# A change to a kernel

A Trainium2 kernel in Tile for eight cores. Each change is traced through the code before it is run; then its result is given, and at the end why.

## The reference

~~~python
import jax, jax.numpy as jnp
from jax import lax
import numpy as np
D_MODEL = 1024
BATCH = 1
SEQ = 128
DEPTH = 2
DEC_BATCH = 1
DEC_SEQ = 1024
PAST_LEN = 128
GRID_W = 64
EXPAND = 2
D_INNER = EXPAND * D_MODEL
N_MIXERS = 2
N_FGROUPS = 8
FG_DIM = D_INNER // N_FGROUPS
N_LRU_HEADS = 8
LRU_HEAD_DIM = D_INNER // N_LRU_HEADS
LRU_C = 8.0
CONV_W = 4
CONV_LEFT = 2
EPS = 1e-6
POS_BASE = 10000.0
kernel_name = "hybrid_fnet_rglru_diffusion_step"
def _rmsnorm(x, g):
    xf = x.astype(jnp.float32)
    y = xf * lax.rsqrt(jnp.mean(xf * xf, axis=-1, keepdims=True) + EPS)
    return (y * g.astype(jnp.float32)).astype(x.dtype)
def _ada(cond, w_ada, b_ada):
    m = jax.nn.silu(cond) @ w_ada + b_ada
    shift, scale, gate = jnp.split(m, 3, axis=-1)
    return shift[..., None, :], scale[..., None, :], gate[..., None, :]
def _grid_pos_embed(n_tokens, dim, dtype):
    rows = n_tokens // GRID_W
    r = jnp.broadcast_to(jnp.arange(rows, dtype=jnp.float32)[:, None], (rows, GRID_W)).reshape(-1)
    col = jnp.broadcast_to(jnp.arange(GRID_W, dtype=jnp.float32)[None, :], (rows, GRID_W)).reshape(-1)
    quarter = dim // 4
    omega = 1.0 / (POS_BASE ** (jnp.arange(quarter, dtype=jnp.float32) / quarter))
    er = r[:, None] * omega
    ec = col[:, None] * omega
    return jnp.concatenate([jnp.sin(er), jnp.cos(er), jnp.sin(ec), jnp.cos(ec)], axis=-1).astype(dtype)
def _fourier_mix(u, w_fmix, b_fmix):
    B, S, _ = u.shape
    ug = u.astype(jnp.float32).reshape(B, S, N_FGROUPS, FG_DIM)
    f = jnp.real(jnp.fft.fft2(ug, axes=(1, 3), norm="ortho")).astype(u.dtype)
    y = jnp.einsum("bsgi,gij->bsgj", f, w_fmix).reshape(B, S, D_INNER)
    return y + b_fmix
def _centred_dwconv(u, w, b):
    S = u.shape[1]
    up = jnp.pad(u, ((0, 0), (CONV_LEFT, CONV_W - 1 - CONV_LEFT), (0, 0)))
    out = b
    for k in range(CONV_W):
        out = out + up[:, k:k + S] * w[k]
    return out
def _blockdiag(u, w, b):
    B, S, _ = u.shape
    y = jnp.einsum("bshi,hij->bshj", u.reshape(B, S, N_LRU_HEADS, LRU_HEAD_DIM), w)
    return y.reshape(B, S, D_INNER) + b
def _lin_combine(e1, e2):
    a1, b1 = e1
    a2, b2 = e2
    return a1 * a2, a2 * b1 + b2
def _rglru_dir(u, w_r, b_r, w_i, b_i, lam, h0, reverse):
    S = u.shape[1]
    f32 = jnp.float32
    r = jax.nn.sigmoid(_blockdiag(u, w_r.astype(f32), b_r.astype(f32)))
    i = jax.nn.sigmoid(_blockdiag(u, w_i.astype(f32), b_i.astype(f32)))
    log_a = -LRU_C * r * jax.nn.softplus(-lam.astype(f32))
    a = jnp.exp(log_a)
    bterm = jnp.sqrt(-jnp.expm1(2.0 * log_a)) * (i * u)
    first = S - 1 if reverse else 0
    last = 0 if reverse else S - 1
    bterm = bterm.at[:, first].add(a[:, first] * h0)
    _, h = lax.associative_scan(_lin_combine, (a, bterm), reverse=reverse, axis=1)
    return h, h[:, last]
def _layer(x, cond, p, kind, h0):
    norm_g, w_ada, b_ada, w_in, w_out = p["norm_g"], p["w_ada"], p["b_ada"], p["w_in"], p["w_out"]
    shift, scale, gate = _ada(cond, w_ada, b_ada)
    h = _rmsnorm(x, norm_g) * (1.0 + scale) + shift
    uz = h @ w_in
    u, z = jnp.split(uz, 2, axis=-1)
    state = None
    if kind == 0:
        y = _fourier_mix(u, p["w_fmix"], p["b_fmix"])
    else:
        uc = _centred_dwconv(u, p["conv_w"], p["conv_b"]).astype(jnp.float32)
        yf, hf = _rglru_dir(uc, p["w_rgate"][0], p["b_rgate"][0], p["w_igate"][0], p["b_igate"][0], p["lam"][0], h0[:, 0], False)
        yb, hb = _rglru_dir(uc, p["w_rgate"][1], p["b_rgate"][1], p["w_igate"][1], p["b_igate"][1], p["lam"][1], h0[:, 1], True)
        y = (yf + yb).astype(x.dtype)
        state = jnp.stack([hf, hb], axis=1)
    out = (y * jax.nn.silu(z)) @ w_out
    return x + gate * out, state
def setup_float32(seed: int = 0) -> dict:
    key = jax.random.key(0)
    ks = iter(jax.random.split(key, 40))
    nrm = lambda shape, s: jax.random.normal(next(ks), shape, jnp.float32) * s
    D, DI = D_MODEL, D_INNER
    def lam_init():
        u = jax.random.uniform(next(ks), (2, DI), jnp.float32, 0.9, 0.999)
        p = u ** (1.0 / LRU_C)
        return jnp.log(p) - jnp.log1p(-p)
    return {
        "x_prompt": nrm((BATCH, SEQ, D), 1.0),
        "x_sample": nrm((DEC_BATCH, DEC_SEQ, D), 1.0),
        "state_lru_1": nrm((DEC_BATCH, 2, DI), 0.5),
        "c": nrm((DEC_BATCH, D), 1.0),
        "c_ctx": nrm((D,), 1.0),
        "norm_g_0": 1.0 + nrm((D,), 0.02),
        "w_ada_0": nrm((D, 3 * D), 0.5 * D ** -0.5),
        "b_ada_0": nrm((3 * D,), 0.02),
        "w_in_0": nrm((D, 2 * DI), D ** -0.5),
        "w_fmix_0": nrm((N_FGROUPS, FG_DIM, FG_DIM), FG_DIM ** -0.5),
        "b_fmix_0": nrm((DI,), 0.02),
        "w_out_0": nrm((DI, D), DI ** -0.5),
        "norm_g_1": 1.0 + nrm((D,), 0.02),
        "w_ada_1": nrm((D, 3 * D), 0.5 * D ** -0.5),
        "b_ada_1": nrm((3 * D,), 0.02),
        "w_in_1": nrm((D, 2 * DI), D ** -0.5),
        "conv_w_1": nrm((CONV_W, DI), CONV_W ** -0.5),
        "conv_b_1": nrm((DI,), 0.02),
        "w_rgate_1": nrm((2, N_LRU_HEADS, LRU_HEAD_DIM, LRU_HEAD_DIM), LRU_HEAD_DIM ** -0.5),
        "b_rgate_1": nrm((2, DI), 0.02),
        "w_igate_1": nrm((2, N_LRU_HEADS, LRU_HEAD_DIM, LRU_HEAD_DIM), LRU_HEAD_DIM ** -0.5),
        "b_igate_1": nrm((2, DI), 0.02),
        "lam_1": lam_init(),
        "w_out_1": nrm((DI, D), DI ** -0.5),
        "final_g": 1.0 + nrm((D,), 0.02),
    }
def reference_float32(x_prompt, x_sample, state_lru_1, c, c_ctx,
              norm_g_0, w_ada_0, b_ada_0, w_in_0, w_fmix_0, b_fmix_0, w_out_0,
              norm_g_1, w_ada_1, b_ada_1, w_in_1, conv_w_1, conv_b_1,
              w_rgate_1, b_rgate_1, w_igate_1, b_igate_1, lam_1, w_out_1,
              final_g):
    layer_params = [
        {"norm_g": norm_g_0, "w_ada": w_ada_0, "b_ada": b_ada_0, "w_in": w_in_0,
         "w_fmix": w_fmix_0, "b_fmix": b_fmix_0, "w_out": w_out_0},
        {"norm_g": norm_g_1, "w_ada": w_ada_1, "b_ada": b_ada_1, "w_in": w_in_1,
         "conv_w": conv_w_1, "conv_b": conv_b_1, "w_rgate": w_rgate_1, "b_rgate": b_rgate_1,
         "w_igate": w_igate_1, "b_igate": b_igate_1, "lam": lam_1, "w_out": w_out_1},
    ]
    cached_states = {1: state_lru_1}
    xc = x_prompt
    new_states = {}
    zero_h = jnp.zeros((x_prompt.shape[0], 2, D_INNER), jnp.float32)
    for i in range(DEPTH):
        kind = i % N_MIXERS
        xc, st = _layer(xc, c_ctx, layer_params[i], kind, zero_h)
        if kind == 1:
            new_states[i] = st
    y_prompt = _rmsnorm(xc, final_g)
    new_state_lru_1 = new_states[1].astype(x_prompt.dtype)
    xs = x_sample + _grid_pos_embed(x_sample.shape[1], D_MODEL, x_sample.dtype)[None]
    dummy_h = jnp.zeros((x_sample.shape[0], 2, D_INNER), jnp.float32)
    for i in range(DEPTH):
        kind = i % N_MIXERS
        h0 = cached_states[i].astype(jnp.float32) if kind == 1 else dummy_h
        xs, _ = _layer(xs, c, layer_params[i], kind, h0)
    y_sample = _rmsnorm(xs, final_g)
    return (y_prompt, y_sample, new_state_lru_1)
_drawn_inputs = setup_float32
def setup_float32(seed=0):
    import zlib
    import numpy as np
    out = dict(_drawn_inputs(seed))
    spreads = {}
    factors = {'state_lru_1': 3.401,
     'norm_g_0': 8.0,
     'b_ada_0': 4.91,
     'b_fmix_0': 8.0,
     'norm_g_1': 3.249,
     'b_rgate_1': 8.0,
     'b_igate_1': 7.177,
     'final_g': 2.837}
    for name, (base, spread) in spreads.items():
        noise = np.random.default_rng([zlib.crc32(name.encode()), seed]).standard_normal(out[name].shape)
        drawn = base * np.exp(spread * noise) if base else spread * noise
        out[name] = __import__('jax').numpy.asarray(drawn.astype(out[name].dtype))
    for name, factor in factors.items():
        out[name] = (out[name] * factor).astype(out[name].dtype)
    return out
def setup_inputs():
    return {k: jnp.asarray(v).astype(jnp.bfloat16) for k, v in setup_float32(0).items()}
def reference(**inputs):
    out = reference_float32(**{k: v.astype(jnp.float32) for k, v in inputs.items()})
    return jax.tree.map(lambda v: v.astype(jnp.bfloat16), out)
~~~

## The kernel

This version passes the check below. Parts that the changes do not touch are left out, as marked.

~~~python
import numpy as np
import ml_dtypes
from contextlib import ExitStack
import concourse.bass as bass
import concourse.tile as tile
from concourse import mybir
from concourse.kernels.custom_comms.operand import get_peer_info
from concourse.libnrt import ArmIdentity
BF = mybir.dt.bfloat16
F32 = mybir.dt.float32
ACT = mybir.ActivationFunctionType
ALU = mybir.AluOpType
RG = [list(range(8))]
C8 = ("core_a", "core_b", "hbm")
EPS = 1e-6
def input_shard_spec():
    return {
        "x_prompt": (None, C8, None),
        "x_sample": (None, C8, None),
        "state_lru_1": (None, None, C8),
        "w_ada_0": (None, C8),
        "b_ada_0": (C8,),
# ... lines 23 to 59 left out
def _arms():
    arms = [ArmIdentity(k, n=512) for k in range(512)]
    return {(a.node_id_4, a.logical): a for a in arms}
def kernel(tc, ins, outs):
    nc = tc.nc
    T = {k: nc.inline_tensor(v, name="tab_" + k) for k, v in _tables().items()}
    dep = mybir.DependencyInfo(mybir.DependencyClass.Sync, mybir.DependencyReason.DATA)
    ET = mybir.EngineType
    with ExitStack() as top:
        sb = top.enter_context(tc.sbuf_pool(name="sb", bufs=1))
        wb = top.enter_context(tc.sbuf_pool(name="wb", bufs=2))
        PP = {}
        pstack = top.enter_context(ExitStack())
        def psum_phase(n, **bufs):
            pstack.close()
            PP.clear()
            for k, b in bufs.items():
                PP[k] = pstack.enter_context(tc.psum_pool(name=f"{k}{n}", bufs=b, reuse_waits="tile"))
        psum_phase(0, bk=8)
        l0 = ExitStack()
        cur = [l0.enter_context(tc.sbuf_pool(name="l0", bufs=1)), l0.enter_context(tc.sbuf_pool(name="w0", bufs=2))]
        def big():
            return PP["big"].tile([128, 1536], F32, name="big")
        def bank(dt=F32):
            return PP["bk"].tile([128, 512 if dt == F32 else 1024], dt, name="bk")
        def banks(n=3):
            return [bank() for _ in range(n)]
        def S(shape, dt, name):
            return sb.tile(shape, dt, name=name)
        def L(shape, dt, name):
            return cur[0].tile(shape, dt, name=name)
        def W(shape, dt, name, **kw):
            return cur[1].tile(shape, dt, name=name, **kw)
        def off(c):
            return 512 * (c // 3) + 144 * (c % 3)
        BANKS = ((0, 3), (3, 3), (6, 2))
        mall = [S([128, 24, 2], F32, f"mall{i}") for i in range(2)]
        HC = ((0, 1), (1, 2), (2, 4), (4, 6), (6, 8))
# ... lines 98 to 103 left out
        def xchg(dst, src, gather):
            sem = sems.pop(0)
            if gather:
                kw = dict(repeat="R p f -> S p R f")
            else:
                kw = dict(rearrange="R p S f -> S p R f")
            inc = cc.remote_dma_broadcast_einops(dst, src, remote_sem=sem, **kw)
            cc.wait_inc(sem, inc, acquire=[dst])
            return cc.last_trigger
        def after(d, t):
            tc.add_manual_dep(d.ins, t.ins.name, dep, reason="order")
            return d
        V_ = nc.vector
        A_ = nc.scalar
        mm = nc.tensor.matmul
        ld = nc.sync.dma_start
        def r128(ap):
            return ap.rearrange("(a p) -> a p", p=128)
        def kp(ap):
            return ap.rearrange("(k p) n -> p k n", p=128)
# ... lines 124 to 132 left out
        for r0, ap in ((0, r128(ins["c"][0, :])), (8, r128(ins["c_ctx"][:]))):
# ... lines 134 to 150 left out
        def memset(shape, dt, name, v):
            t = S(shape, dt, name)
            nc.gpsimd.memset(t[:], v)
            return t
# ... lines 155 to 157 left out
        def preload(name):
            A_.preload_act_table_set(name)
# ... lines 160 to 163 left out
        def transp_rows(src, n, name):
            ps = bank(BF)
            nc.tensor.transpose(ps[:, 0:n], src[0:n, :], idb[0:n, 0:n])
            o = S([128, n], F32, name)
            V_.tensor_copy(o[:], ps[:, 0:n])
            return o
# ... lines 170 to 190 left out
        scv = scT[:].rearrange("p (j k) -> p k j", j=2)
        def ada(i, bias):
            ps = bank()
            for t in range(3):
                for k in range(8):
                    mm(ps[:, 2 * t:2 * t + 2], lhsT=wada[i][:, k, 128 * t:128 * t + 128], rhs=scv[:, k, :],
                       start=k == 0, stop=k == 7)
            mo = S([128, 3, 2], F32, f"mo{i}")
            last = V_.tensor_tensor(mo[:], ps[:, 0:6].rearrange("p (t j) -> p t j", j=2),
                             bias.unsqueeze(2).broadcast_to([128, 3, 2]), ALU.add)
            xchg(mall[i][:].rearrange("p (r t) j -> p r (t j)", r=8), mo[:].rearrange("p t j -> p (t j)"), True)
            return last
        def gscale(i, g):
            gs = S([128, 8, 2], F32, f"gs{i}")
            V_.scalar_tensor_tensor(gs[:], mall[i][:, 8:16, :], 1.0, g.unsqueeze(2).broadcast_to([128, 8, 2]), ALU.add, ALU.mult)
            return gs
        xn = L([128, 1024], BF, "xn")
        xpn = L([16, 1024], BF, "xpn")
        pA2 = transp_rows(prA2, 11, "pA2")
        xT = [S([128, 8, 144], F32, f"xT{i}") for i in range(2)]
        pxT = [bank() for _ in range(2)]
        def res_t(c0, c1):
            for c in range(c0, c1):
                nc.tensor.transpose(pxT[c // 4][:, 128 * (c % 4):128 * (c % 4) + 128], xpos[:, 128 * c:128 * c + 128], idf[:])
        def res_copy(copy, h):
            copy(xT[0][:, 4 * h:4 * h + 4, 16:144], pxT[h][:].rearrange("p (c s) -> p c s", c=4))
        res_t(0, 6)
        res_copy(V_.tensor_copy, 0)
# ... lines 219 to 221 left out
        V_.tensor_scalar(xn[:, hv[0]], xpos[:, hv[0]], ss[:, 0:1], None, ALU.mult)
        A_.activation(xpn[:], xp[:], ACT.Copy, scale=ss[0:16, 2:3])
        V_.tensor_scalar(xn[:, hv[1]], xpos[:, hv[1]], ss[:, 0:1], None, ALU.mult)
        h0 = L([128, 8, 144], BF, "h0")
        pts = [bank(BF) for _ in range(4)]
        ptp = bank(BF)
        AB = L([128, 2, 512], BF, "AB")
        pab = [bank() for _ in range(3)][0:3:2]
        def xn_t(h):
            for c in range(4 * h, 4 * h + 4):
                nc.tensor.transpose(pts[c // 2][:, 128 * (c % 2):128 * (c % 2) + 128], xn[:, 128 * c:128 * c + 128], idb[:])
# ... lines 233 to 236 left out
        for h in range(2):
            for ab in range(2):
                for k in range(2):
                    mm(pab[h][:, 256 * ab:256 * ab + 256],
                       lhsT=chan[:, k, 256 * ab + 128 * h:256 * ab + 128 * h + 128], rhs=wfm[:, k, :], start=k == 0, stop=k == 1)
        gs0 = gscale(0, pA2[:, 3:11])
        sh0 = mall[0][:, 0:8, :]
        hp = L([128, 8, 16], F32, "hp")
        def mod(c):
            src = pts[c // 2][:, 128 * (c % 2):128 * (c % 2) + 128]
            if c // 2 % 2:
                V_.tensor_scalar(h0[:, c, 16:144], src, gs0[:, c, 0:1], sh0[:, c, 0:1], ALU.mult, ALU.add)
            else:
                A_.activation(h0[:, c, 16:144], src, ACT.Identity, bias=sh0[:, c, 0:1], scale=gs0[:, c, 0:1])
        mod(2)
        V_.tensor_tensor(hp[:], ptp[:, 0:128].rearrange("p (c s) -> p c s", c=8), gs0[:, :, 1:2].broadcast_to([128, 8, 16]), ALU.mult)
        V_.tensor_tensor(h0[:, :, 0:16], hp[:], sh0[:, :, 1:2].broadcast_to([128, 8, 16]), ALU.add)
        htr = []
        for i, (c0, c1) in enumerate(HC):
            for c in range(c0, c1):
                if c != 2:
                    mod(c)
            htr.append(xchg(hall[i][:].rearrange("p r k f -> p r (k f)"), h0[:, c0:c1, :].rearrange("p k f -> p (k f)"), True))
        res_copy(V_.tensor_copy, 1)
        preload("silu_and_others")
        for it in range(2):
            V_.tensor_copy(AB[:, it, :], pab[it][:])
        ps = bank(BF)
        for c in range(8):
            nc.tensor.transpose(ps[:, 16 * c:16 * c + 16], xp[:, 128 * c:128 * c + 128], idb[0:16, 0:16])
        V_.tensor_copy(xT[0][:, :, 0:16], ps[:, 0:128].rearrange("p (c s) -> p c s", c=8))
        def dtp(nm):
            return ins[nm][:, :].rearrange("d (t p) -> (d t) p", p=128)
        small = [(prB, 0, r128(ins["b_ada_1"][:])), (prB, 3, r128(ins["b_fmix_0"][:])), (prB, 5, r128(ins["norm_g_1"][:])),
                 (prC, 0, r128(ins["conv_b_1"][:])), (prC, 2, dtp("conv_w_1")),
                 (prC, 10, dtp("b_rgate_1")), (prC, 14, dtp("b_igate_1")), (prC, 18, dtp("lam_1")),
                 (prC, 22, ins["state_lru_1"][0, :, :].rearrange("d (t p) -> (d t) p", p=128))]
        def ld_small(n):
            for _ in range(n):
                dst, r0, ap = small.pop(0)
                ld(dst[r0:r0 + ap.shape[0], :], ap)
        after(ld(wz0[:], w0[:, :, bass.ds(pid * 256 + 2048, 256)]), htr[3])
        cst = L([128, 2, 1025], BF, "cst")
# ... lines 280 to 287 left out
        wo0 = wb.tile([128, 16, 1024], BF, name="w32")
        wo_src = ins["w_out_0"][:, :].rearrange("(ct p) n -> p ct n", p=128)
        for g in range(4):
            ld(wo0[:, 4 * g:4 * g + 4, :], wo_src[:, 4 * g:4 * g + 4, :])
            if g < 3:
                ld_small(2 if g < 2 else 1)
        w1 = kp(ins["w_in_1"][:, :])
        wu1 = wb.tile([128, 8, 2048], BF, name="w32")
        def mm_h(ps, w, t, k, start, stop):
            q = next(i for i, (c0, c1) in enumerate(HC) if c0 <= k < c1)
            kk = k - HC[q][0]
            for hf in range(2):
                mm(ps[hf][:], lhsT=w[:, k, 128 * t:128 * t + 128], rhs=hall[q][:, 4 * hf:4 * hf + 4, kk, 16:144], start=start, stop=stop)
            mm(ps[2][:, 0:128], lhsT=w[:, k, 128 * t:128 * t + 128], rhs=hall[q][:, :, kk, 0:16], start=start, stop=stop)
        up = [banks(), banks()]
        for c0, c1 in HC:
            for t in range(2):
# ... lines 305 to 308 left out
        UF = [L([128, 4, 256], BF, f"UF{t}") for t in range(2)]
        Uo = [L([128, 513], BF, f"Uo{t}") for t in range(2)]
        for t in range(2):
            nc.gpsimd.memset(uT[t][:, 1024:1025], 0.0)
            A_.copy(uT[t][:, 512:1024], up[t][1][:])
            V_.tensor_copy(uT[t][:, 0:512], up[t][0][:])
            A_.copy(uT[t][:, 1025:1153], up[t][2][:, 0:128])
            rev = uT[t][:, 513:1025][:, ::-1]
            V_.tensor_tensor(Ue[t][:, 0:512], uT[t][:, 0:512], rev, ALU.add)
            V_.tensor_tensor(Uo[t][:], uT[t][:, 0:513], uT[t][:, 512:1025][:, ::-1], ALU.subtract)
            nc.gpsimd.tensor_copy(Ue[t][:, 512:513], uT[t][:, 512:513])
            for i, (U, op) in enumerate(((Ue, ALU.add), (Ue, ALU.subtract), (Uo, ALU.subtract), (Uo, ALU.add))):
                V_.tensor_tensor(UF[t][:, i, :], U[t][:, 0:256], U[t][:, 257:513][:, ::-1], op)
        g0 = []
        def zgate(t):
            zp = banks()
            for k in range(8):
                mm_h(zp, wz0, t, k, k == 0, k == 7)
            g = W([128, 1152], BF, name="g0")
            A_.activation(g[:, 1024:1152], zp[2][:, 0:128], ACT.Silu)
            for hf in range(2):
                A_.activation(g[:, 512 * hf:512 * hf + 512], zp[hf][:], ACT.Silu)
            g0.append(g)
        zgate(0)
        V = L([128, 4, 512], BF, "V")
        for m in range(4):
            ps = bank()
            eo, mm_ = divmod(m, 2)
            for par in range(2):
                for t in range(2):
                    mm(ps[:, 256 * par:256 * par + 256], lhsT=UF[t][:, 2 * eo + par, 128 * mm_:128 * mm_ + 128],
                       rhs=AB[:, t, 256 * eo:256 * eo + 256], start=t == 0, stop=t == 1)
            if m == 3:
                A_.copy(V[:, m, :], ps[:])
            else:
                V_.tensor_copy(V[:, m, :], ps[:])
        v5 = L([1, 512], BF, "v5")
        ps = bank()
        for eo, U in ((0, Ue), (1, Uo)):
            for t in range(2):
                mm(ps[0:1, 256 * eo:256 * eo + 256], lhsT=U[t][:, 256:257], rhs=AB[:, t, 256 * eo:256 * eo + 256],
                   start=t == 0, stop=t == 1)
        V_.tensor_copy(v5[:], ps[0:1, :])
        Vp = L([128, 512], BF, "Vp")
        ps = bank()
        for t in range(2):
            mm(ps[:], lhsT=uT[t][:, 1025:1153], rhs=AB[:, t, :], start=t == 0, stop=t == 1)
        A_.copy(Vp[:], ps[:])
        pB = transp_rows(prB, 13, "pB")
# ... lines 358 to 360 left out
        for t in range(2):
# ... lines 362 to 364 left out
            bf_ = pB[:, 3 + t:4 + t]
            pp, fq, fp = banks()
            mm(pp[:, 0:128], lhsT=Vp[:, 128 * t:128 * t + 128], rhs=prt[:, 0:128], start=True, stop=False)
            mm(pp[:, 0:128], lhsT=Vp[:, 256 + 128 * t:384 + 128 * t], rhs=prt[:, 128:256], start=False, stop=True)
            ve = v5[0:1, 128 * t:128 * t + 128]
            vo = v5[0:1, 256 + 128 * t:384 + 128 * t]
            def vs(m, par):
                return V[:, m, 256 * par + 128 * t:256 * par + 128 * t + 128]
            for m in range(2):
                mm(pp[:, 128:129], lhsT=vs(m, 0), rhs=cst[:, m, 512:513], start=m == 0, stop=False)
            mm(pp[:, 128:129], lhsT=ve, rhs=alt[0:1, 0:1], start=False, stop=True)
            for par in range(2):
                o = fq[:, 256 * par:256 * par + 256]
                for m in range(2):
                    mm(o, lhsT=vs(2 + m, par), rhs=cst[:, m, 513 + 256 * par:769 + 256 * par], start=m == 0, stop=m == 1 and par == 0)
                if par:
                    mm(o, lhsT=vo, rhs=alt[0:1, :], start=False, stop=True)
            for par in range(2):
                o = fp[:, 256 * par:256 * par + 256]
                for m in range(2):
                    mm(o, lhsT=vs(m, par), rhs=cst[:, m, 256 * par:256 * par + 256], start=m == 0, stop=m == 1 and par == 1)
                if not par:
                    mm(o, lhsT=ve, rhs=alt[0:1, :], start=False, stop=True)
            def nat(ap):
                return ap.rearrange("p (j two) -> p two j", two=2)
            def par_(ap):
                return ap.rearrange("p (two j) -> p two j", two=2)
            Pb = W([128, 512], BF, name="Pb")
            Qs = W([128, 512], BF, name="Qs")
            Y = W([128, 1024], BF, name="Y0")
            V_.scalar_tensor_tensor(y0s[t][:, :, 0:16], pp[:, 0:128].rearrange("p (r s) -> p r s", r=8), bf_,
                                    g[:, 1024:1152].rearrange("p (r s) -> p r s", r=8), ALU.add, ALU.mult)
            V_.tensor_scalar(Y[:, 512:513], pp[:, 128:129], bf_, None, ALU.add)
            V_.tensor_copy(nat(Qs[:]), par_(fq[:]))
            A_.activation(nat(Pb[:]), par_(fp[:]), ACT.Identity, bias=bf_)
            V_.tensor_tensor(Y[:, 0:512], Pb[:, 0:512], Qs[:], ALU.subtract)
            V_.tensor_tensor(Y[:, 513:1024][:, ::-1], Pb[:, 1:512], Qs[:, 1:512], ALU.add)
            muls.append(V_.tensor_tensor(y0s[t][:, :, 16:144], Y[:].rearrange("p (r s) -> p r s", r=8),
                             g[:, 0:1024].rearrange("p (r s) -> p r s", r=8), ALU.mult))
            xchg(y0a[t][:], y0s[t][:], False)
        for t, k0, k1, c0, c1 in ((0, 0, 2, 0, 2048), (0, 2, 3, 0, 2048), (0, 3, 4, 0, 1024), (1, 3, 4, 1024, 2048), (1, 4, 6, 0, 2048), (1, 6, 8, 0, 2048)):
            after(ld(wu1[:, k0:k1, c0:c1], w1[:, k0:k1, c0:c1]), muls[t])
        wr = [[None, None], [None, None]]
        for gi, nm in enumerate(("w_rgate_1", "w_igate_1")):
            for d in range(2):
                w = S([128, 2, 256], BF, f"wg{gi}{d}")
                ld(w[:], kp(ins[nm][d, 0, :, :]))
                wr[gi][d] = w
        pC = transp_rows(prC, 26, "pC")
        def lam_consts():
            lam = pC[:, 18:22]
            e1 = S([128, 4], F32, "e1")
            A_.activation(e1[:], lam, ACT.Abs)
            A_.activation(e1[:], e1[:], ACT.Exp, scale=-1.0)
            A_.activation(e1[:], e1[:], ACT.Ln, bias=1.0)
            sp = S([128, 4], F32, "sp")
            V_.tensor_scalar(sp[:], lam, -1.0, 0.0, ALU.mult, ALU.max)
            V_.tensor_tensor(sp[:], sp[:], e1[:], ALU.add)
            sp4n = S([128, 4], F32, "sp4n")
            sp2 = S([128, 4], F32, "sp2")
            V_.tensor_scalar(sp4n[:], sp[:], -4.0, None, ALU.mult)
            V_.tensor_scalar(sp2[:], sp[:], 2.0, None, ALU.mult)
            bh = S([128, 8], F32, "bh")
            V_.tensor_scalar(bh[:], pC[:, 10:18], 0.5, None, ALU.mult)
            diag = S([128, 8, 128], BF, "diag")
            for i in range(8):
                V_.tensor_scalar(diag[:, i, :], idb[:], pC[:, 2 + i:3 + i], None, ALU.mult)
            return sp4n, sp2, bh, diag
        def out_mm(wo, ya, ps, t, b):
            c0, n = BANKS[b]
            for c in range(c0, c0 + n):
                for r in range(8):
                    mm(ps[b][:, 144 * (c - c0):144 * (c - c0) + 144], lhsT=wo[:, 2 * r + t, 128 * c:128 * c + 128], rhs=ya[:, r, :],
                       start=t == 0 and r == 0 and c == c0, stop=t == 1 and r == 7 and c == c0 + n - 1)
        def out_evac(ps, gate, xin, xout, b):
            c0, n = BANKS[b]
            for c in range(c0, c0 + n):
                o = ps[b][:, 144 * (c - c0):144 * (c - c0) + 144]
                V_.scalar_tensor_tensor(xout[:, c, 16:144], o[:, 16:144], gate[:, c, 0:1], xin[:, c, 16:144], ALU.mult, ALU.add)
                V_.scalar_tensor_tensor(xout[:, c, 0:16], o[:, 0:16], gate[:, c, 1:2], xin[:, c, 0:16], ALU.mult, ALU.add)
        po = banks()
        for b in range(3):
            out_mm(wo0, y0a[0], po, 0, b)
        preload("natural_log_exp_and_others")
        sp4n, sp2, bh, diag = lam_consts()
        gs1 = gscale(1, pB[:, 5:13])
        for b in range(3):
# ... lines 452 to 457 left out
        R = S([128, 146], F32, "R")
        nc.gpsimd.memset(R[:, 144:146], 1.0)
        V_.tensor_copy(xg[:, :, 144:146], sh1)
        for b, (c0, n) in enumerate(BANKS):
            out_evac(po, mall[0][:, 16:24, :], xT[0], xT[1], b)
            A_.activation(sq[:, c0:c0 + n, :], xT[1][:, c0:c0 + n, :], ACT.Square)
            for j, sl, w in ((0, slice(16, 144), 128), (1, slice(0, 16), 16)):
                V_.tensor_tensor(xg[:, c0:c0 + n, sl], xT[1][:, c0:c0 + n, sl],
                                 gs1[:, c0:c0 + n, j:j + 1].broadcast_to([128, n, w]), ALU.mult)
        es.close()
        l0.close()
        cur[0] = top.enter_context(tc.sbuf_pool(name="l1", bufs=1, reuse_waits="tile"))
        cur[1] = top.enter_context(tc.sbuf_pool(name="w1", bufs=2, reuse_waits="tile"))
        u1a = [L([128, 8, 146], BF, f"u1a{t}") for t in range(2)]
        y1a = [L([128, 8, 144], BF, f"y1a{t}") for t in range(2)]
# ... lines 473 to 476 left out
        sems = list(cc.sems)
        cats = [L([128, 1158], BF, f"cat{t}") for t in range(2)]
        for t in range(2):
            for c0, c1 in ((0, 2), (1026, 1029), (1157, 1158)):
                nc.gpsimd.memset(cats[t][:, c0:c1], 0.0)
        ubs = [L([128, 2], F32, f"ub{t}") for t in range(2)]
        def cat_part(eng, t, r0, r1, j):
            c0, w, src = (2, 128, u1a[t][:, r0:r1, 16:144]) if j == 0 else (1029, 16, u1a[t][:, r0:r1, 0:16])
            dst = cats[t][:, c0 + w * r0:c0 + w * r1].rearrange("p (r s) -> p r s", r=r1 - r0)
            if eng is A_:
                A_.activation(dst, src, ACT.Identity, bias=ubs[t][:, j:j + 1])
            else:
                V_.tensor_scalar(dst, src, ubs[t][:, j:j + 1], None, ALU.add)
        u1s = [L([128, 8, 146], BF, f"u1s{t}") for t in range(2)]
        g1 = [L([128, 8, 144], BF, f"g1{t}") for t in range(2)]
        trigs = []
        for t in range(2):
            ps = banks()
            def u_mm(r, k):
                b = r // 3
                c0, n = BANKS[b]
                mm(ps[b][:, 146 * (r - c0):146 * (r - c0) + 146], lhsT=wu1[:, k, 256 * r + 128 * t:256 * r + 128 * t + 128],
                   rhs=xg[:, k, :], start=k == 0 and r == c0, stop=k == 7 and r == c0 + n - 1)
            if t == 0:
                pss = bank()
                for k in range(8):
                    for r in range(8):
                        u_mm(r, k)
                    for c in {5: range(6), 7: range(6, 8)}.get(k, ()):
                        mm(pss[:, 0:144], lhsT=ones[:], rhs=sq[:, c, :], start=c == 0, stop=c == 7)
                A_.activation(R[:, 0:144], pss[:, 0:144], ACT.Ln, bias=epst[:], scale=1.0 / 1024)
                A_.activation(R[:, 0:144], R[:, 0:144], ACT.Exp, scale=-0.5)
                preload("exp_and_others")
            else:
                for r in range(8):
                    for k in range(8):
                        u_mm(r, k)
            for b, (c0, n) in enumerate(BANKS):
                if t and b == 2:
                    A_.copy(ubs[0][:], u1a[0][:, 0, 144:146])
                    cat_part(A_, 0, 0, 3, 0)
                    cat_part(V_, 0, 3, 8, 0)
                    cat_part(A_, 0, 0, 8, 1)
                V_.tensor_tensor(u1s[t][:, c0:c0 + n, :], ps[b][:, 0:146 * n].rearrange("p (r s) -> p r s", r=n),
                                 R[:].unsqueeze(1).broadcast_to([128, n, 146]), ALU.mult)
            trigs.append(xchg(u1a[t][:], u1s[t][:], False))
        wz1 = wb.tile([128, 8, 2048], BF, name="w32")
        for g in range(4):
            after(ld(wz1[:, :, 512 * g:512 * g + 512], w1[:, :, 2048 + 512 * g:2560 + 512 * g]), trigs[1])
        gB = S([128, 1024], BF, "gB")
        after(ld(gB[:], ins["final_g"][:].partition_broadcast(128)), trigs[1])
        wo1 = wb.tile([128, 16, 1024], BF, name="w32")
        wo1_src = ins["w_out_1"][:, :].rearrange("(ct p) n -> p ct n", p=128)
        for g in range(4):
            after(ld(wo1[:, 4 * g:4 * g + 4, :], wo1_src[:, 4 * g:4 * g + 4, :]), trigs[1])
        uc = [L([128, 1152], BF, f"uc{t}") for t in range(2)]
        def gate_mm(gi, d, jt):
            ps = big()
            for k in range(2):
                for o0, n in ((0, 512), (512, 512), (1024, 128)):
                    mm(ps[:, o0:o0 + n], lhsT=wr[gi][d][:, k, 128 * jt:128 * jt + 128], rhs=uc[k][:, o0:o0 + n],
                       start=k == 0, stop=k == 1)
            return ps
        V_.tensor_copy(ubs[1][:], u1a[1][:, 0, 144:146])
        for r0, r1, j in ((0, 5, 0), (5, 8, 0), (0, 8, 1)):
            cat_part(V_, 1, r0, r1, j)
        psum_phase(1, bk=5, big=1)
        for t in range(2):
            ps = banks()
            b_ = pC[:, t:t + 1]
            for j, (o0, n, i0) in enumerate(((0, 512, 0), (512, 512, 512), (1024, 128, 1027))):
                for k in range(4):
                    mm(ps[j][:, 0:n], lhsT=diag[:, 2 * k + t, :], rhs=cats[t][:, i0 + k:i0 + k + n], start=k == 0, stop=k == 3)
                if j == 1:
                    V_.tensor_scalar(uc[t][:, o0:o0 + n], ps[j][:, 0:n], b_, None, ALU.add)
                else:
                    A_.activation(uc[t][:, o0:o0 + n], ps[j][:, 0:n], ACT.Identity, bias=b_)
        first = gate_mm(0, 0, 0)
        psum_phase(2, bk=2, big=2)
        xn1 = W([128, 1152], F32, name="a", bufs=4)[:].rearrange("p (c s) -> p c s", c=8)
        nc.gpsimd.tensor_tensor(xn1, xg[:, :, 0:144], R[:, 0:144].unsqueeze(1).broadcast_to([128, 8, 144]), ALU.mult)
        for j, sl, w in ((0, slice(16, 144), 128), (1, slice(0, 16), 16)):
            nc.gpsimd.tensor_tensor(h1[:, :, sl], xn1[:, :, sl], sh1[:, :, j:j + 1].broadcast_to([128, 8, w]), ALU.add)
        def z_mm(t, b, ps, dep_on=None):
            c0, n = BANKS[b]
            for r in range(c0, c0 + n):
                for k in range(8):
                    m = mm(ps[:, 144 * (r - c0):144 * (r - c0) + 144], lhsT=wz1[:, k, (2 * r + t) * 128:(2 * r + t) * 128 + 128],
                           rhs=h1[:, k, :], start=k == 0 and r == c0, stop=k == 7 and r == c0 + n - 1)
                    if dep_on is not None:
                        after(m, dep_on)
                        dep_on = None
        def g1v(t, b):
            c0, n = BANKS[b]
            return g1[t][:, c0:c0 + n, :].rearrange("p r s -> p (r s)")
        st = S([128, 4], F32, "st")
        y1s = [L([128, 8, 144], BF, f"y1s{t}") for t in range(2)]
        un = {}
        yd = {}
        def gates(jt, d):
            x = 2 * d + jt
            rp = gate_mm(0, d, jt) if (jt, d) != (0, 0) else first
            a = W([128, 1152], F32, name="a", bufs=4)
            A_.activation(a[:], rp[:, 0:1152], ACT.Tanh, bias=bh[:, x:x + 1], scale=0.5)
            ip = gate_mm(1, d, jt)
            ti = W([128, 1152], BF, name="ti")
            A_.activation(ti[:], ip[:, 0:1152], ACT.Tanh, bias=bh[:, 4 + x:5 + x], scale=0.5)
            q = W([128, 1152], BF, name="q", bufs=3)
            last = A_.activation(q[:], a[:], ACT.Tanh, bias=sp2[:, x:x + 1], scale=sp2[:, x:x + 1])
            A_.activation(a[:], a[:], ACT.Exp, bias=sp4n[:, x:x + 1], scale=sp4n[:, x:x + 1])
            iu = W([128, 1152], BF, name="iu", bufs=3)
            un[jt, d] = (a, q, iu, ti)
            return last
        def gated_in(jt, d):
            a, q, iu, ti = un[jt, d]
            V_.tensor_scalar(ti[:], ti[:], 1.0, None, ALU.add)
            V_.tensor_tensor(iu[:], ti[:], uc[jt][:], ALU.mult)
            V_.scalar_tensor_tensor(iu[:], a[:], 1.0, iu[:], ALU.add, ALU.mult)
        def root(jt, d):
            q = un[jt, d][1]
            A_.activation(q[:], q[:], ACT.Sqrt, scale=0.25)
        def times(eng, jt, d):
            _, q, iu, _ = un[jt, d]
            eng.tensor_tensor(iu[:], iu[:], q[:], ALU.mult)
        def scan(jt, d):
            x = 2 * d + jt
            a, q, iu, _ = un[jt, d]
            y = W([128, 1152], BF, name=f"y{d}", bufs=2 - d)
            init = pC[:, 22 + x:23 + x]
            def rv(z, s0, e0):
                return z[:, s0:e0][:, ::-1] if d else z[:, s0:e0]
            V_.tensor_tensor_scan(rv(y, 0, 1024), rv(a, 0, 1024), rv(iu, 0, 1024), init, ALU.mult, ALU.add)
            V_.tensor_tensor_scan(rv(y, 1024, 1152), rv(a, 1024, 1152), rv(iu, 1024, 1152), 0.0, ALU.mult, ALU.add)
            e = 1024 if d else 1151
            (A_.copy if jt else nc.gpsimd.tensor_copy)(st[:, x:x + 1], y[:, e:e + 1])
            yd[jt, d] = y
        def y_out(jt):
            for s0, s1, o0, o1 in ((0, 1024, 16, 144), (1024, 1152, 0, 16)):
                (V_ if jt else nc.gpsimd).tensor_tensor(y1s[jt][:, :, o0:o1], yd[jt, 0][:, s0:s1].rearrange("p (r s) -> p r s", r=8),
                                 yd[jt, 1][:, s0:s1].rearrange("p (r s) -> p r s", r=8), ALU.add)
            xchg(y1a[jt][:], y1s[jt][:], False)
        yz = []
        def gated(t):
            o = L([128, 8, 144], BF, f"yz{t}")
            if t:
                V_.tensor_tensor(o[:], y1a[t][:], g1[t][:], ALU.mult)
            else:
                for r0 in (0, 4):
                    nc.gpsimd.tensor_tensor(o[:, r0:r0 + 4, :], y1a[t][:, r0:r0 + 4, :], g1[t][:, r0:r0 + 4, :], ALU.mult)
            yz.append(o)
        xrow = xT[0][:].rearrange("p c s -> p (c s)")[:, 0:1024]
        gateB = S([128, 1024], F32, "gateB")
        dg = W([128, 1152], F32, name="a", bufs=4)[:, 0:1024].rearrange("p (c s) -> p c s", c=8)
        nc.gpsimd.tensor_tensor(dg, idf[:].unsqueeze(1).broadcast_to([128, 8, 128]),
                                gate1[:, :, 0:1].broadcast_to([128, 8, 128]), ALU.mult)
        def rows(dst, f):
            for h in range(2):
                ps = bank()
                for c in range(4):
                    f(ps[:, 128 * c:128 * c + 128], 4 * h + c)
                V_.tensor_copy(dst[:, 512 * h:512 * h + 512], ps[:])
        gates(0, 0)
        rows(xrow, lambda o, c: nc.tensor.transpose(o, xT[1][:, c, 16:144], idf[:]))
        gated_in(0, 0)
        gates(0, 1)
        rows(gateB, lambda o, c: mm(o, lhsT=onesf[:], rhs=dg[:, c, :], start=True, stop=True))
        gated_in(0, 1)
        gates(1, 0)
        for b in range(3):
            ps = bank()
            z_mm(0, b, ps)
            V_.tensor_copy(g1v(0, b), ps[:, 0:144 * BANKS[b][1]])
        gated_in(1, 0)
        for jt, d in ((0, 0), (0, 1), (1, 0)):
            root(jt, d)
        times(V_, 0, 0)
        times(nc.gpsimd, 0, 1)
        times(nc.gpsimd, 1, 0)
        scan(0, 0)
        scan(0, 1)
        y_out(0)
        late = gates(1, 1)
        root(1, 1)
        for r0 in (0, 4):
            A_.activation(g1[0][:, r0:r0 + 4, :], g1[0][:, r0:r0 + 4, :], ACT.Silu)
        for b in range(3):
            ps = bank() if b < 2 else big()
            z_mm(1, b, ps, late if b == 0 else None)
            A_.activation(g1v(1, b), ps[:, 0:144 * BANKS[b][1]], ACT.Silu)
        preload("natural_log_exp_and_others")
        scan(1, 0)
        gated_in(1, 1)
        times(V_, 1, 1)
        gated(0)
        scan(1, 1)
        y_out(1)
        xchg(sta[:], st[:], True)
        psum_phase(3, bk=8)
        pr_ = [bank() for _ in range(5)]
        pc_ = bank()
        RC = ((0, 256), (256, 512), (512, 768), (768, 896), (896, 1024))
        def out_row(t, q, r0=0, r1=8):
            n0, n1 = RC[q]
            for r in range(r0, r1):
                mm(pr_[q][:, 0:n1 - n0], lhsT=yz[t][:, r, 16:144], rhs=wo1[:, 2 * r + t, n0:n1],
                   start=t == 0 and r == 0, stop=t == 1 and r == 7)
        def out_col(t):
            for c in range(8):
                for r in range(8):
                    mm(pc_[:, 16 * c:16 * c + 16], lhsT=wo1[:, 2 * r + t, 128 * c:128 * c + 128], rhs=yz[t][:, r, 0:16],
                       start=t == 0 and r == 0 and c == 0, stop=t == 1 and r == 7 and c == 7)
        for r0 in (0, 4):
            for q in range(5):
                out_row(0, q, r0, r0 + 4)
        gated(1)
        xf = W([128, 1152], F32, name="a", bufs=4)[:, 0:1024]
        xq = W([128, 1152], BF, name="q", bufs=3)[:, 0:1024]
        xw = W([128, 1152], BF, name="iu", bufs=3)[:, 0:1024]
        sq = W([128, 1152], BF, name="ti")[:, 0:1024]
        acc = S([128, 5], F32, "acc")
        rr = S([128, 2], F32, "rr")
        fs = W([128, 1152], BF, name="y0")[:, 0:1024]
        fp_ = W([128, 1152], BF, name="y1", bufs=1)[0:16, 0:1024]
        for q in range(5):
            sl = slice(*RC[q])
            out_row(1, q)
            V_.tensor_tensor(xf[:, sl], pr_[q][:, 0:RC[q][1] - RC[q][0]], gateB[:, sl], ALU.mult)
            V_.tensor_tensor(xq[:, sl], xf[:, sl], xrow[:, sl], ALU.add)
            A_.activation(sq[:, sl], xq[:, sl], ACT.Square, accum_out=acc[:, q:q + 1])
            nc.gpsimd.tensor_tensor(xw[:, sl], xq[:, sl], gB[:, sl], ALU.mult)
        V_.tensor_reduce(rr[:, 1:2], acc[:, 0:4], mybir.AxisListType.X, ALU.add)
        V_.tensor_scalar(rr[:, 1:2], rr[:, 1:2], 1.0 / 1024, EPS, ALU.mult, ALU.add)
        A_.activation(rr[:, 0:1], acc[:, 4:5], ACT.Ln, bias=rr[:, 1:2], scale=1.0 / 1024)
        A_.activation(rr[:, 0:1], rr[:, 0:1], ACT.Exp, scale=-0.5)
        for hh in range(2):
            V_.tensor_scalar(fs[:, 512 * hh:512 * hh + 512], xw[:, 512 * hh:512 * hh + 512], rr[:, 0:1], None, ALU.mult)
        def prompt_out():
# ... lines 714 to 717 left out
            V_.tensor_tensor(xp1[:, 0], pc_[:, 0:128].rearrange("p (c s) -> p c s", c=8),
                             gate1[:, :, 1:2].broadcast_to([128, 8, 16]), ALU.mult)
            V_.tensor_tensor(xpb[:, 0], xp1[:, 0], xT[1][:, :, 0:16], ALU.add)
            A_.activation(xpb[:, 1], xpb[:, 0], ACT.Square)
            pn = bank(BF)
            for c in range(8):
                nc.tensor.transpose(pn[0:16, 128 * c:128 * c + 128], xpb[:, 0, c, :], idb[:])
            ps = bank()
            for c in range(8):
                mm(ps[0:16, 0:1], lhsT=xpb[:, 1, c, :], rhs=ones[:, 0:1], start=c == 0, stop=c == 7)
            rp_ = S([16, 1], F32, "rp_")
            A_.activation(rp_[:], ps[0:16, 0:1], ACT.Ln, bias=epst[0:16, :], scale=1.0 / 1024)
            A_.activation(rp_[:], rp_[:], ACT.Exp, scale=-0.5)
            V_.scalar_tensor_tensor(fp_, pn[0:16, :], rp_[:], gB[0:16, :], ALU.mult, ALU.mult)
        by = _arms()
# ... lines 733 to 755 left out
        V_.tensor_copy(stp[:], sta[:].rearrange("p r (d t) -> p d r t", d=2))
        ps, = banks(1)
        nc.tensor.transpose(ps[0:32, 0:128], stp[:].rearrange("p d r t -> p (d r t)"), idf[:])
        sto = S([32, 128], BF, "sto")
# ... lines 760 to 764 left out
~~~

## The check

Each version is built for the chip and then run in the instruction-level simulator with its race detector on. The run must end, and the outputs must be finite and agree with the reference within bounds. A version can fail by a data race, a semaphore race, a deadlock, NaN or inf, wrong values, a read of memory that it has not written, or a refusal by the build. The simulator fills memory that was never written with NaN and refuses most reads of bytes that still belong to an earlier tile. Tile gives a tile its slot at its first write; tiles of one tag take their slots in the order in which the code first writes them, while other ready work may be reordered; a deadlock over slots is found when the kernel is built.

## Change 1, to the kernel above

~~~diff
--- before.py
+++ after.py
@@ -572,6 +572,8 @@
         st = S([128, 4], F32, "st")
         y1s = [L([128, 8, 144], BF, f"y1s{t}") for t in range(2)]
         un = {}
+        halfs = S([128, 1], F32, "halfs")
+        nc.gpsimd.memset(halfs[:], 0.5)
         yd = {}
         def gates(jt, d):
             x = 2 * d + jt
@@ -594,7 +596,7 @@
             V_.scalar_tensor_tensor(iu[:], a[:], 1.0, iu[:], ALU.add, ALU.mult)
         def root(jt, d):
             q = un[jt, d][1]
-            A_.activation(q[:], q[:], ACT.Sqrt, scale=0.25)
+            (nc.gpsimd.tensor_tensor(q[:], q[:], halfs[:].broadcast_to([128, 1152]), ALU.pow) if jt == 0 and d == 0 else A_.activation(q[:], q[:], ACT.Sqrt, scale=0.25))
         def times(eng, jt, d):
             _, q, iu, _ = un[jt, d]
             eng.tensor_tensor(iu[:], iu[:], q[:], ALU.mult)
~~~

### Trace

1. Hunk one: a new tile `halfs`, shape [128, 1], F32, own tag in pool `sb` (bufs=1), filled with 0.5 by `nc.gpsimd.memset`. It adds one word of payload per partition. Hunk two: `root(jt, d)` branches. For (0, 0) GpSimd runs `tensor_tensor(q[:], q[:], halfs[:].broadcast_to([128, 1152]), ALU.pow)` in place on the BF tile `q`; otherwise the old `ACT.Sqrt, scale=0.25` remains. No PSUM bank, semaphore number or tag rotation changes.

2. Who writes `halfs` before it is read? `nc.gpsimd.memset(halfs[:], 0.5)` covers all 128 partitions, under that name, and nothing else writes it. The first reader is `root(0, 0)`, also on GpSimd. The Trainium skill's GPSIMD page warns that consecutive Pool instructions are no barrier between Q7 cores; here core k reads only partitions 16k to 16k+15, which it wrote itself, and Tile records the RAW dependency on the tile in any case. Initialisation is closed by the memset line.

3. Are the operands legal for GpSimd? `q` comes from `W([128, 1152], BF, name="q", bufs=3)` and `halfs` from `S(...)`, both SBUF, so the ban on PSUM is not touched. Shapes are [128, 1152] on output and both inputs, the second with step 0. Mixed BF and F32 inputs also occur in `nc.gpsimd.tensor_tensor(xn1, xg..., R...)`, if `xg` is BF, but its declaration is in a left-out stretch. Whether the builder takes `ALU.pow` in a GpSimd `tensor_tensor` is something the Trainium skill does not say; no printed line refuses it. This remains a residual risk.

4. Ordering of `q` for (0, 0): written by ScalarE `last = A_.activation(q[:], a[:], ACT.Tanh, ...)`, then read and written by the GpSimd pow, then read by `times(V_, 0, 0)` on VectorE. All three go through the tile handle stored in `un[0, 0]`, so Tile draws ACT to Pool to DVE waits. The in-place access uses identical element order for input and output. Slots of tag `q`: first writes in the order (0,0), (0,1), (1,0) fill 3 slots; (1,1) reuses the first only after `times(V_, 0, 0)`, which does not depend on (1,1). No cycle appears.

5. Neighbours on GpSimd: after the pow come `times(nc.gpsimd, 0, 1)` and `times(nc.gpsimd, 1, 0)`, whose roots stay on ScalarE. The pow waits only for a ScalarE tanh issued long before. No wait returns to it from later work, so the queue cannot close a loop.

6. Domain of the pow: can the base be negative? `sp` is softplus(-lam), positive, and `q = tanh(sp2*t + sp2)` with t in [-1, 1] gives an argument of at least 0 apart from rounding. At t = -1 the fused scale and bias give exactly 0, and 0 to the power 0.5 is 0. NaN is not produced by the base.

7. Does the pow compute what the removed activation computed? An ACTIVATE computes func(scale * in + bias), per the Trainium skill's ScalarE page, so the old line gives sqrt(0.25 q) = 0.5 sqrt(q). The new one gives q to the power 0.5 = sqrt(q). The ratio is 2. At q = 0.16 the old value is 0.2, the new one 0.4.

8. Is the factor taken up elsewhere? Follow the algebra. `bh` and `scale=0.5` make ti = tanh(x/2), so i = (1 + ti)/2. `gated_in` forms `ti + 1`, times `uc`, times `a + 1`: that is 2·i·u·(1 + a). With log_a = -4 sp (1 + t), q = tanh(-log_a/2) = (1 - a)/(1 + a), so sqrt(1 - a²) = (1 + a) sqrt(q). The reference term needs the product halved, and the 0.25 under the root supplied that half. `times(V_, 0, 0)` is a plain multiply and `gated_in` is unchanged. Nothing restores it: `iu` for (0, 0) is doubled.

9. Where does it surface? `scan(0, 0)` feeds the doubled `iu`. Over the prompt columns 1024 to 1151 the initial value is 0.0 and the recurrence is linear, so `y[:, 1151:1152]` comes out at twice its value. `st[:, 0:1]` takes it and `xchg(sta[:], st[:], True)` sends it to the state output. Half of the forward state channels on every core are thus doubled. `y_out(0)` carries the error into both token outputs as well. Values remain finite.

10. Weighing: the lost factor 0.25 is met on every schedule and gives a 2x error in a direct output. A builder refusal of the pow operand is only possible, with no printed line behind it. The forecast is finite but wrong values.

Verdict before the run: it gives wrong values (chance of passing: 3 in 100).

### Result

The version gave wrong values.

~~~text
AssertionError: relative error 4.895465e-01 > 2e-2
assert 0.4895465166945814 < 0.02
~~~

## Trying a fix

Steps 7 to 9 found it: the pow drops `scale=0.25`, doubling `iu` for (0, 0). Relative error 4.895465e-01 against 2e-2 fits that; the message names no output. `times(V_, 0, 0)` can supply the missing 0.5 and keep the pow.

~~~diff
--- before.py
+++ after.py
@@ -652,5 +652,5 @@
         for jt, d in ((0, 0), (0, 1), (1, 0)):
             root(jt, d)
-        times(V_, 0, 0)
+        V_.scalar_tensor_tensor(un[0, 0][2][:], un[0, 0][2][:], 0.5, un[0, 0][1][:], ALU.mult, ALU.mult)
         times(nc.gpsimd, 0, 1)
         times(nc.gpsimd, 1, 0)
~~~

The new line forms 0.5 * iu * q, with `q` now holding the root, so the product equals the old one up to rounding. It has the same operands and engine as the multiply it replaces, and adds no tile, semaphore or slot. The failing run already built and reached the comparison, so the pow operands were accepted. What remains is a small difference between pow and the activation's root, or a NaN from a slightly negative `q`; both seem unlikely. Chance of passing: 95 in 100.

The patched version passed the check.

The run confirms that the missing factor was the fault and that 0.5 in the product restores it; the patched version was not run on a chip. The patch cures the fault and adds no ordering. It gives up no part of the change: the pow stays on GpSimd. The `V_.tensor_scalar` line of `gated_in` could carry the factor for (0, 0) instead. The run does not show which output the message measured.

## Why change 1 failed

The deciding rule is on the Trainium skill's ScalarE page: an ACTIVATE gives func(scale * in + bias), so a scale acts inside the root. Before the change, `scale=0.25` in `root` gave every pair its half, and the plain multiply in `times` relied on it. A chip that evaluates the pow as written would get the same factor of 2 (not run).

The trace in hindsight. The forecast of the trace was right, and for the real cause. Steps 7, 8 and 9 decide the case, and they hold on recount.

Step 5 overstates: "The pow waits only for a ScalarE tanh issued long before". The pow also depends on the `halfs` memset, as step 2 says; no cycle follows.

Step 3 left open whether `ALU.pow` on GpSimd is accepted. The failing run got as far as comparing values and the patched version passed, so the build and the simulator take it. Its remark on `xg` rested on a left-out declaration. GpSimd pow on a chip is not run.

The error is near 0.5, which would fit the state: one of its four (direction, tile) groups doubles, and with groups of similar norm the relative L2 error is sqrt(1/4). That reading is likely, not shown.

To carry over. When a ScalarE activation is replaced by an ALU op, write out func(scale * in + bias) with its scale and bias, and check that the new op, or another line on the way to the result, still carries what they supplied.
